# A change to a kernel

A Trainium2 kernel in raw Bass. Each change is traced through the code before it is run; then its result is given, and at the end why.

## The inputs

From the reference program:

~~~python
D_MODEL = 1024
BATCH = 1
SEQ = 256
DEPTH = 2
GRID_W = 64
Q_BLOCK = 128
EPS = 1e-6
A_HEADS = 8
A_KV_HEADS = 2
A_GROUP = A_HEADS // A_KV_HEADS
A_HEAD_DIM = 64
AXIAL_THETA = 10000.0
B_HEADS = 8
B_QK_DIM = 32
B_V_DIM = 2 * B_QK_DIM
B_ROT_DIM = B_QK_DIM // 4
ROPE_THETA = 500000.0
C_HEADS = 8
C_Q_RANK = 384
C_KV_RANK = 256
C_NOPE_DIM = 64
C_ROPE_DIM = 32
C_V_DIM = 64
MLA_THETA = 10000.0
N_BRANCH = 3
BRANCH_W = 512
D_FF = 4 * D_MODEL
A_Q_W = A_HEADS * A_HEAD_DIM
A_KV_W = A_KV_HEADS * A_HEAD_DIM
B_QK_W = B_HEADS * 2 * B_QK_DIM
B_V_W = B_HEADS * B_V_DIM
GATE_W = N_BRANCH * D_MODEL
IN_SIZES = (A_Q_W, A_KV_W, A_KV_W, B_QK_W, B_QK_W, B_V_W, C_Q_RANK, C_KV_RANK, C_ROPE_DIM, GATE_W)
IN_COLS = A_Q_W + 2 * A_KV_W + 2 * B_QK_W + B_V_W + C_Q_RANK + C_KV_RANK + C_ROPE_DIM + GATE_W
D_POOL = D_MODEL // 2
POOL_WINDOWS = (2, 4, 8, 16)
N_POOL_GROUPS = len(POOL_WINDOWS)
POOL_GROUP = D_POOL // N_POOL_GROUPS
D_ATTN = D_MODEL // 2
HEAD_DIM = 64
TOP_K = 2
def setup_inputs(seed=0):
    out = dict(first_inputs(seed))
    for name, value in second_inputs(seed + 1).items():
        if name != "x":
            out[name + "_2"] = value
    return out
def setup_inputs(seed=0):
    import zlib
    import numpy as np
    out = dict(_drawn_inputs(seed))
    spreads = {}
    factors = {'a_q_norm': 8.0, 'a_k_norm': 8.0, 'b_subln': 3.457, 'c_q_norm': 8.0, 'c_kv_norm': 8.0}
    for name, (base, spread) in spreads.items():
        noise = np.random.default_rng([zlib.crc32(name.encode()), seed]).standard_normal(out[name].shape)
        drawn = base * np.exp(spread * noise) if base else spread * noise
        out[name] = __import__('jax').numpy.asarray(drawn.astype(out[name].dtype))
    for name, factor in factors.items():
        out[name] = (out[name] * factor).astype(out[name].dtype)
    return out
~~~

## The kernel

This version passes the check below. Parts that the changes do not touch are left out, as marked.

~~~python
import math
from contextlib import ExitStack
import concourse.bass as bass
import numpy as np
from concourse import mybir
F32 = mybir.dt.float32
F32R = mybir.dt.float32r
U32 = mybir.dt.uint32
ALU = mybir.AluOpType
ACT = mybir.ActivationFunctionType
AX = mybir.AxisListType
D, S, DEPTH, GRID_W, EPS = 1024, 256, 2, 64, 1e-6
P = 128
NTOK = S // P
KD = D // P
A_HEADS, A_KV, A_DIM = 8, 2, 64
B_HEADS, B_QK, B_ROT = 8, 32, 8
C_HEADS, C_QRANK, C_KVRANK, C_NOPE, C_ROPE, C_V = 8, 384, 256, 64, 32, 64
C_DIM = C_NOPE + C_ROPE
HV = 64
HEADS = 8
YW = HEADS * HV
NBR = 3
D_FF, D_FF2, D_FFE, NEXP = 4096, 2816, 3584, 8
POOL_WINDOWS = (2, 4, 8, 16)
PATTERNS = ((128, 1), (512, 4), (2048, 16))
W = 512
OA_Q, OA_K, OA_V = 0, 512, 640
OB_Q, OB_K, OB_V = 768, 1280, 1792
OC_Q, OC_KV, OC_KR = 2304, 2688, 2944
MIX_W = 2976
GATE_W = NBR * D
# ... lines 33 to 41 left out
ROPE_W = 2 * (64 + B_ROT + C_ROPE)
TAB_W = P + NTOK * ROPE_W + P
BIG_W = 2 * NTOK * S + NTOK * len(POOL_WINDOWS) * S + 2 * P
def rope_rows(pos, dim, theta):
    inv = np.float32(theta) ** (-np.arange(0, dim, 2, dtype=np.float32) / np.float32(dim))
    ang = pos.astype(np.float32)[:, None] * inv[None, :].astype(np.float32)
    c, s = np.cos(ang), np.sin(ang)
    return np.concatenate([c, c], 1), np.concatenate([-s, s], 1)
def make_tables():
# ... lines 51 to 55 left out
    iota = np.tile(np.arange(P), (P, 1))
    small = np.concatenate([np.eye(P), rope, iota], 1).astype(np.float32)
    d = t[:, None] - t[None, :]
    count = sum(((d >= 0) & (d % dil == 0) & (d <= win)).astype(np.float32) for win, dil in PATTERNS)
# ... lines 60 to 68 left out
    return small, big
def columns(w, rows, c0, width, k0=0, per=4):
    for k in range(0, rows, per * P):
        n = min(per * P, rows - k) // P
        yield (lambda r, k=k, n=n: w(r, k0 + k, n * P, c0, width).rearrange("(c p) n -> p c n", p=P), n, width)
def at_layer(w, rows):
    flat = w.rearrange("l r n -> (l r) n")
    def get(layer, k, n, c0, width):
        if isinstance(layer, int):
            return flat[layer * rows + k:layer * rows + k + n, c0:c0 + width]
        return flat[bass.ds(layer * rows + k, n), c0:c0 + width]
    return get
def ffn_steps(groups, gated):
    up = ("gate", "up") if gated else ("up",)
    for g in range(groups + 1):
        for n, kind in enumerate(up):
            if g < groups:
                yield kind, g, 0
                if n == 0 and g:
                    yield "turn", g - 1, 0
                yield kind, g, 1
# ... lines 90 to 92 left out
            if g:
                if gated:
                    yield "down", g - 1, n
                else:
                    yield "down", g - 1, 0
                    yield "down", g - 1, 1
FF1_STEPS = list(ffn_steps(D_FF // W, False))
FF2_STEPS = list(ffn_steps(-(-D_FF2 // W), True))
FFE_STEPS = list(ffn_steps(D_FFE // W, True))
TILE_STEPS = ("gate", "up", "down")
def ffn_tiles(steps, gate, up, down, hidden):
    for kind, g, k in steps:
        w = min(W, hidden - g * W)
        if kind in ("gate", "up"):
            yield from columns(gate if kind == "gate" else up, D // 2, g * W, w, k0=k * D // 2)
        elif kind == "down":
            yield from columns(down, w, k * W, W, k0=g * W)
RAW, RAW_E, SPLIT = 3, 6, 2
CREDIT = {"lo": RAW, "used": SPLIT, "fA": NTOK, "fB": NTOK, "fC": NTOK, "xn": 1, "fG": 1}
TURNS1 = [("ln1", 4), ("cc", 4), ("qa", 2), ("ka", 2), ("qb", 2), ("kb", 2), ("pa", 8), ("pb", 8),
          ("qc", 4), ("kc", 4), ("pc", 8), ("y", 6), ("mrg", 4), ("ln2", 4), ("ff", 16)]
TURNS2 = [("mix", 4), ("dt", 2), ("q2", 2), ("k2", 2), ("p2", 8), ("y2", 4), ("ffn", 4), ("ff", 12)]
TURNS3 = TURNS2[:-1] + [("rt", 1), ("place", 1)]
TURNSE = [("take", 2), ("give", 1), ("ff", 7)]
def starts(turns):
    out, at = {}, 0
    for name, n in turns:
        out[name] = at
        at += n
    return out, at
STEP_LAYER1 = 68
STEP_EXPERT = 3
PLAIN = ("qa", "ka", "qb", "kb", "pa", "pb", "qc", "kc", "pc", "q2", "k2", "p2", "rt", "place",
         "give")
def rises(tiles, turns, a, b, c, norms, powers, banks, branches, preps=0, relu=0):
    return dict(fG=0, lo=tiles, used=tiles, hi=tiles, tp=starts(turns)[1],
                th=sum(n for name, n in turns if name not in PLAIN), fA=NTOK * a, fB=NTOK * b, fC=NTOK * c, xn=NTOK * norms, pw=powers, sb=banks, br=branches, prep=preps, relu=relu)
R1 = rises(72, TURNS1, 20, 13, 1, 2, 10, 32, 3, 4, 16)
RF = rises(0, [], 0, 0, 0, 1, 2, 0, 0)
R2 = rises(49, TURNS2, 16, 4, 1, 2, 8, 8, 1)
R3 = rises(13, TURNS3, 4, 3, 0, 2, 8, 8, 1)
RE = rises(42, TURNSE, 0, 0, 1, 0, 0, 0, 0)
RE.update(fA=7, fB=7, fG=4)
class Span:
    def __init__(self, turns, rise, base, turn=0, tiles=(), ring=RAW, first=0):
        self.start, self.turn, self.rise, self.base = starts(turns)[0], turn, rise, base
        self.tiles, self.ring, self.first = tiles, ring, first
    def value(self, fixed, rise):
        return self.turn * rise + fixed if rise else fixed
    def at(self, name, k):
        return self.value(self.base[name] + CREDIT.get(name, 0) + k, self.rise[name])
    def bank(self, k):
        return (self.base["tp"] + k) % 2
    def empty(self, k):
        return self.value((self.base["tp"] + k) // 2 + 1, self.rise["tp"] // 2)
    def turned(self, k):
        return self.value((self.base["tp"] + k) // 2 + 2, self.rise["tp"] // 2)
    def landed(self, j):
        return self.value(16 * ((self.tile(j) - self.first) // self.ring + 1), 16 * (self.rise["lo"] // self.ring))
    def buffer(self, j):
        return (self.tile(j) - self.first) % self.ring
    def tile(self, j):
        return self.base["lo"] + j
def after(base, rise, rounds=1):
    return {k: base[k] + rise[k] * rounds for k in rise}
BASE1 = {k: 0 for k in R1}
BASEF = after(BASE1, R1, DEPTH)
BASE2 = after(BASEF, RF)
BASE3 = after(BASE2, R2)
BASEE = after(BASE3, R3)
def build(nc, a, out):
    ctx = ExitStack()
    with ctx:
        def sb(name, shape, dt=F32):
            return ctx.enter_context(nc.sbuf_tensor(name, shape, dt))
        def sem(name):
            return ctx.enter_context(nc.semaphore(name))
        x_sb = sb("x_res", [P, NTOK, D])
        hT = sb("hT", [P, 2, 16, S], F32R)
        work = sb("work", [P, 20288])
        raw = sb("raw", [P, RAW, 4 * W])
        whi = sb("w_high", [P, SPLIT, 4 * W], F32R)
        wlo = sb("w_low", [P, SPLIT, 4 * W], F32R)
        gains = sb("gains", [P, G2_W])
        tab = sb("tables", [P, TAB_W])
        probs = sb("probs", [P, 4, NTOK, S])
        probsT = sb("probsT", [P, 2, NTOK, S])
        scr = sb("scratch", [P, W])
        negmax = sb("negmax", [P, 32, NTOK])
        rowsum = sb("rowsum", [P, 32, NTOK])
        rinv = sb("rinv", [P, 32, NTOK])
        meansq = sb("meansq", [P, 2, 16])
        rstd = sb("rstd", [P, 2, 16])
        neghalf = sb("neghalf", [P, 16])
        lam = sb("lam", [P, 8])
# ... lines 188 to 196 left out
        psum = ctx.enter_context(nc.psum_tensor("acc", [P, 8, W], F32))
        SETS = {"A": (0, 1), "B": (2, 3), "C": (4, 5)}
        TB = (6, 7)
        def region(at, *shape):
            n = int(np.prod(shape))
            v = work[:, at:at + n]
            return v if len(shape) == 1 else v.rearrange("p (a b) -> p a b", a=shape[0])
# ... lines 204 to 218 left out
        count = big[:, 0:NTOK * S].rearrange("p (a b) -> p a b", a=NTOK)
# ... lines 220 to 234 left out
        s_hi, s_lo, s_used = sem("w_high_ready"), sem("w_low_ready"), sem("w_tile_used")
# ... lines 236 to 257 left out
        WIN_W = [W] * 5 + [MIX_W - 5 * W] + [W] * 6
# ... lines 259 to 262 left out
        T_UQ = len(tiles1)
        UQ_W = (W, 256)
        for g in range(2):
            tiles1 += columns(uq, C_QRANK, g * W, UQ_W[g])
        T_UKV = len(tiles1)
        for g in range(2):
            tiles1 += columns(ukv, C_KVRANK, g * W, W, per=1)
        T_BR = len(tiles1)
# ... lines 271 to 273 left out
        T_OUT = len(tiles1)
        for h in range(2):
            tiles1 += columns(w_o, D, h * W, W)
        T_FF = len(tiles1)
        tiles1 += ffn_tiles(FF1_STEPS, None, ff1, ff2, D_FF)
        assert len(tiles1) == R1["lo"]
# ... lines 280 to 285 left out
        T_POOL = len(mixer2)
# ... lines 287 to 293 left out
        tiles3 = fix(mixer2, 1)
        assert len(tiles2) == R2["lo"] and len(tiles3) == R3["lo"], (len(tiles2), len(tiles3))
        wge, wue, wde = (at_layer(a[n].rearrange("m e r c -> (m e) r c"), r) for n, r in (
            ("moe_wg_2", D), ("moe_wu_2", D), ("moe_wd_2", D_FFE)))
        tilese = list(ffn_tiles(FFE_STEPS, wge, wue, wde, D_FFE))
        assert len(tilese) == RE["lo"]
        span1 = lambda r: Span(TURNS1, R1, BASE1, r, tiles1)
        spanf = Span([], RF, BASEF)
        span2 = Span(TURNS2, R2, BASE2, 0, tiles2)
        span3 = Span(TURNS3, R3, BASE3, 0, tiles3)
        spane = lambda r: Span(TURNSE, RE, BASEE, r, tilese, RAW_E, BASEE["lo"])
        spang = Span([], RF, BASEE)
        raws = [raw[:, b] for b in range(RAW)]
        raws_e = raws + [region(4 * W * b, 4 * W) for b in range(RAW_E - RAW)]
        def raw_of(m, j):
            b = m.buffer(j)
            return (raws_e[b], s_rawe[b]) if m.ring == RAW_E else (raws[b], s_raw[b])
        def rounds(eng, body):
            eng.wait_ge(s_rounds, 1)
            with eng.Fori(0, NEXP) as e:
                n = eng.value_load(rounds_i[0:1, 0, bass.ds(e, 1)], min_val=1, max_val=2)
                before = eng.value_load(rounds_i[0:1, 1, bass.ds(e, 1)], min_val=0, max_val=2 * NEXP)
                with eng.Fori(0, n) as b:
                    body(spane(before + b), e)
        block = ctx.enter_context(nc.Block())
        @block.sync
        def _(sp):
            sp.sem_inc(s_lo, RAW)
            sp.sem_inc(s_xn, 1)
            sp.dma_start(x_sb[:], a["x"][0].rearrange("(i p) d -> p i d", p=P)).then_inc(s_in, 16)
            sp.dma_start(tab[:], a["tables"]).then_inc(s_in, 16)
            sp.dma_start(w_route[:], a["w_router_2"][0].rearrange("(c p) e -> p c e", p=P)).then_inc(s_wr, 16)
            def load(m, r, j0, j1):
                for j in range(j0, j1):
                    src, n, w = m.tiles[j]
                    buf, landed = raw_of(m, j)
                    sp.wait_ge(s_lo, m.at("lo", j + 1 - m.ring))
                    sp.dma_start(buf[:, 0:n * w].rearrange("p (c n) -> p c n", c=n), src(r)).then_inc(landed, 16)
            def gain(cols, src, done):
                sp.dma_start(gains[:, cols[0]:cols[1]], src.partition_broadcast(P)).then_inc(done, 16)
            with sp.Fori(0, DEPTH) as r:
                m = span1(r)
                sp.wait_ge(s_xn, m.at("xn", 0))
                gain((0, G1_W), a["gains1"][bass.ds(r, 1), :].rearrange("a n -> (a n)"), s_gain)
                load(m, r, 0, len(tiles1))
            sp.wait_ge(s_xn, spanf.at("xn", 0))
            gain((2 * D, 3 * D), a["final_g"], s_gain2)
            gain((0, 2 * D), a["gains2"][0, 0:2 * D], s_gain2)
            sp.dma_start(big, a["big"]).then_inc(s_big, 16)
            load(span2, 0, 0, RAW)
            sp.wait_ge(s_xn, span2.at("xn", 0))
            gain((2 * D, 3 * D), a["gains2"][0, 2 * D:3 * D], s_gain2)
            load(span2, 0, RAW, T_FF2 + RAW)
            sp.wait_ge(s_xn, span3.at("xn", 0))
            gain((0, 3 * D), a["gains2"][1, :], s_gain2)
            load(span2, 0, T_FF2 + RAW, len(tiles2))
            load(span3, 0, 0, len(tiles3))
            sp.wait_ge(s_xn, spang.at("xn", 0))
            gain((0, D), a["final_norm_2"], s_gain2)
            rounds(sp, lambda m, e: load(m, e, 0, len(tilese)))
            sp.wait_ge(s_xn, spang.at("xn", NTOK))
            sp.dma_start(out[0].rearrange("(i p) d -> p i d", p=P), xn).then_inc(s_out, 16)
            sp.wait_ge(s_out, 16)
        @block.gpsimd
        def _(pool):
            nc.gpsimd.memset(neghalf[:], -0.5).then_inc(s_const, 1)
            nc.gpsimd.memset(meansq[:], 1.0).then_inc(s_const, 1)
            pool.wait_ge(s_const, 2)
            with pool.Fori(0, (BASEE["pw"] + RF["pw"]) // 2) as r:
                for b in range(2):
                    pool.wait_ge(s_pow_in, 2 * r + (b + 1))
                    nc.gpsimd.tensor_tensor(rstd[:, b], meansq[:, b], neghalf[:], ALU.pow).then_inc(s_pow, 1)
        @block.scalar
        def _(act):
            def high(m, j):
                t = m.tile(j)
                n, w = m.tiles[j][1:]
                buf, landed = raw_of(m, j)
                act.wait_ge(landed, m.landed(j))
                act.wait_ge(s_used, m.at("used", j + 1 - SPLIT))
                nc.scalar.activation(whi[:, t % SPLIT, 0:n * w], buf[:, 0:n * w], ACT.Copy)\
                  .then_inc(s_hi, 1)
            def ahead(m, j):
                if j + 1 < len(m.tiles):
                    high(m, j + 1)
            def turned_high(m, k, view, blocks, cols):
                b = m.bank(k)
                act.wait_ge(s_tp, m.at("tp", k + 1))
                src = psum[:, TB[b], 0:blocks * cols].rearrange("p (c t) -> p c t", c=blocks)
                nc.scalar.activation(view, src, ACT.Copy).then_inc(s_thi, 1)
            def normed_high(m, stage):
                for n in range(4):
                    i, c = n // 2, n % 2
                    turned_high(m, m.start[stage] + n, hT[:, 0, 4 * c:4 * c + 4, i * P:(i + 1) * P], 4, P)
            def plain_turn(m, k, dst, parts, blocks, cols, scale):
                b = m.bank(k)
                act.wait_ge(s_tp, m.at("tp", k + 1))
                src = psum[0:parts, TB[b], 0:blocks * cols].rearrange("p (c t) -> p c t", c=blocks)
                nc.scalar.activation(dst, src, ACT.Copy, scale=scale).then_inc(s_tf[b], 1)
            def softmax_exp(m, n):
                act.wait_ge(s_nm, m.at("sb", n + 1))
                for i in range(NTOK):
                    ins = nc.scalar.activation(probs[:, n % 4, i], psum[:, n % 4, i * S:(i + 1) * S], ACT.Exp,
                                               bias=negmax[:, n, i:i + 1], accum_out=rowsum[:, n, i:i + 1])
                ins.then_inc(s_pr, 1)
            def evac(m, key, j, dst, w, func=ACT.Copy):
                act.wait_ge(s_used, m.at("used", j + 1))
                for i in range(NTOK):
                    ins = nc.scalar.activation(dst(i), psum[:, SETS[key][i], 0:w], func)
                    ins.then_inc(s_free[key], 1)
            def ffn(m, steps, j, hidden, a0):
                use, turn, gated = a0, m.start["ff"], steps is not FF1_STEPS
                for kind, g, k in steps:
# ... lines 407 to 410 left out
                    elif kind in ("act_up", "act_gate"):
                        if kind == "act_gate":
                            evac(m, "A", j - 1, lambda i: ff_s[:, i, 0:w], w, ACT.Silu)
                        elif not gated:
                            act.wait_ge(s_used, m.at("used", j))
                            for i in range(NTOK):
                                nc.scalar.activation(ff_s[:, i, 0:w], psum[:, SETS["A"][i], 0:w], ACT.Relu)\
                                  .then_inc(s_relu, 1)
                        use += 1
                    elif kind == "turn":
                        c = 8 + 4 * (g % 2)
                        for i in range(NTOK):
                            turned_high(m, turn, hT[:, 0, c:c + w // P, i * P:(i + 1) * P], w // P, P)
                            turn += 1
            act.sem_inc(s_used, SPLIT)
            with act.Fori(0, DEPTH) as r:
                m = span1(r)
                high(m, 0)
                normed_high(m, "ln1")
                act.wait_ge(s_lam, r + 1)
                nc.scalar.activation(lam[:, 2:4], lam[:, 0:2], ACT.Exp).then_inc(s_lame, 1)
                for g in range(12):
                    ahead(m, 2 * g)
                    ahead(m, 2 * g + 1)
                    key, w = "AB"[g % 2], WIN_W[g]
                    if g < 6:
                        evac(m, key, 2 * g + 1, lambda i: mix[:, i, WIN_0[g]:WIN_0[g] + w], w)
                    else:
                        evac(m, key, 2 * g + 1, lambda i: gts[:, i, (g - 6) * W:(g - 5) * W], w, ACT.Sigmoid)
                for i in range(NTOK):
                    turned_high(m, m.start["cc"] + 2 * i, hT[:, 0, 0:3, i * P:(i + 1) * P], 3, P)
                    turned_high(m, m.start["cc"] + 2 * i + 1, hT[:, 0, 3:5, i * P:(i + 1) * P], 2, P)
                for g in range(2):
                    ahead(m, T_UQ + g)
                    evac(m, "AB"[g], T_UQ + g, lambda i: q_c[:, i, g * W:g * W + UQ_W[g]], UQ_W[g])
                for g in range(2):
                    ahead(m, T_UKV + 2 * g)
                    ahead(m, T_UKV + 2 * g + 1)
                    key = "AB"[g]
                    act.wait_ge(s_used, m.at("used", T_UKV + 2 * g + 2))
                    for i in range(NTOK):
                        src = psum[:, SETS[key][i], :].rearrange("p (h e) -> p h e", h=4)
                        kd = k_c[:, i].rearrange("p (h e) -> p h e", h=8)[:, 4 * g:4 * g + 4, 0:C_NOPE]
                        vd = v_c[:, i].rearrange("p (h e) -> p h e", h=8)[:, 4 * g:4 * g + 4, :]
                        nc.scalar.activation(kd, src[:, :, 0:C_NOPE], ACT.Copy)
                        nc.scalar.activation(vd, src[:, :, C_NOPE:], ACT.Copy).then_inc(s_free[key], 1)
                for i in range(NTOK):
                    plain_turn(m, m.start["qa"] + i, qT_a[:, :, i * P:(i + 1) * P], P, 4, P, A_DIM ** -0.5)
# ... lines 459 to 466 left out
                for h in range(B_HEADS + 1):
# ... lines 468 to 470 left out
                    if h:
                        b = m.bank(m.start["pb"] + h - 1)
                        act.wait_ge(s_tp, m.at("tp", m.start["pb"] + h))
                        nc.scalar.activation(probsT[:, (h - 1) % 2], psum[:, TB[b]].rearrange(
                            "p (c t) -> p c t", c=2), ACT.Copy).then_inc(s_tf[b], 1)
                for stage, dst, scale in (("qc", qT_c, C_DIM ** -0.5), ("kc", kT_c, 1.0)):
                    for n in range(4):
# ... lines 478 to 492 left out
            def mixer2_act(m):
# ... lines 494 to 506 left out
                for n in range(8):
                    act.wait_ge(s_nm, m.at("sb", n + 1))
                    for i in range(NTOK):
                        ins = nc.scalar.activation(probs[:, n % 4, i], probs[:, n % 4, i], ACT.Exp,
# ... lines 511 to 520 left out
            mixer2_act(span3)
            act.wait_ge(s_rt, 1)
            nc.scalar.activation(route[:, 24:26], route[:, 16:18], ACT.Exp).then_inc(s_rte, 1)
            def expert(m, e):
                high(m, 0)
                for n in range(2):
                    turned_high(m, m.start["take"] + n, hT[:, 0, 4 * n:4 * n + 4, 0:P], 4, P)
                plain_turn(m, m.start["give"], give, P, 2, P, 1.0)
                j, turn = 0, m.start["ff"]
                for kind, g, k in FFE_STEPS:
                    if kind in TILE_STEPS:
                        ahead(m, j)
                        j += 1
                        if kind == "down" and g == D_FFE // W - 1:
                            act.wait_ge(s_used, m.at("used", j))
                            nc.scalar.activation(y_e[:, k * W:(k + 1) * W], psum[:, 2 + k], ACT.Copy)\
                              .then_inc(s_free["C"], 1)
                    elif kind == "act_gate":
                        act.wait_ge(s_used, m.at("used", j))
                        nc.scalar.activation(ff_s[:, 0], psum[:, 0], ACT.Silu).then_inc(s_free["A"], 1)
                    elif kind == "turn":
                        c = 8 + 4 * (g % 2)
                        turned_high(m, turn, hT[:, 0, c:c + 4, 0:P], 4, P)
                        turn += 1
            rounds(act, expert)
        @block.vector
        def _(dve):
            chain = {"base": 0, "n": 0, "rise": 0}
            powers = [0]
            def link(m, ins):
                chain["n"] += 1
                ins.then_inc(s_step, 1)
                fixed = chain["base"] + chain["n"]
                dve.wait_ge(s_step, m.turn * chain["rise"] + fixed if chain["rise"] else fixed)
            def low(m, j):
                t = m.tile(j)
                n, w = m.tiles[j][1:]
                hi = whi[:, t % SPLIT, 0:n * w].bitcast(F32)
                dve.wait_ge(s_hi, m.at("hi", j + 1))
                nc.vector.tensor_tensor(wlo[:, t % SPLIT, 0:n * w], raw_of(m, j)[0][:, 0:n * w], hi, ALU.subtract)\
                  .then_inc(s_lo, 1)
            def ahead(m, j):
                if j + 1 < len(m.tiles):
                    low(m, j + 1)
            split_turns = [0]
            def turned_low(m, k, chunks, cols, blocks, width):
                b = m.bank(k)
                split_turns[0] += 1
                dve.wait_ge(s_thi, m.at("th", split_turns[0]))
                src = psum[:, TB[b], 0:blocks * width].rearrange("p (c t) -> p c t", c=blocks)
                nc.vector.tensor_tensor(hT[:, 1, chunks, cols], src, hT[:, 0, chunks, cols].bitcast(F32),
                                        ALU.subtract).then_inc(s_tf[b], 1)
            def quarter_low(m, stage):
                for n in range(4):
                    i, c = n // 2, n % 2
                    turned_low(m, m.start[stage] + n, slice(4 * c, 4 * c + 4), slice(i * P, (i + 1) * P), 4, P)
            def slot(m):
                return meansq[:, (m.base["pw"] + powers[0]) % 2]
            def power(m, ins):
                r = rstd[:, (m.base["pw"] + powers[0]) % 2]
                powers[0] += 1
                ins.then_inc(s_pow_in, 1)
                dve.wait_ge(s_pow, m.at("pw", powers[0]))
                return r
            def rms(m, src, gain, dst, junk, n, part=None):
                r = power(m, nc.vector.tensor_tensor_reduce(out=junk, in0=src, in1=src, scale=1.0 / n, scalar=EPS,
                                                            op0=ALU.mult, op1=ALU.add, accum_out=slot(m)[:, 0:1]))
                return nc.vector.scalar_tensor_tensor(out=dst, in0=src, scalar=r[:, 0:1], in1=gain,
                                                      op0=ALU.mult, op1=ALU.mult)
            def norm(m, g0, dst):
                for i in range(NTOK):
                    rms(m, x_sb[:, i], gains[:, g0:g0 + D], dst[:, i], xn[:, i], D).then_inc(s_xn, 1)
            def over(v, h):
                return v.unsqueeze(1).broadcast_to([P, h, v.shape[-1]])
            def each(v, n):
                return v.unsqueeze(2).broadcast_to([P, v.shape[-1], n])
            def heads(v, h):
                return v.rearrange("p (h e) -> p h e", h=h)
            def rotate(m, src, dst, cos, sin, axes, u, v):
# ... lines 600 to 614 left out
                return u, v
            def accumulate(m, key, use, half, j):
                dve.wait_ge(s_used, m.at("used", j + 1))
                for i in range(NTOK):
                    xs = x_sb[:, i, half * W:(half + 1) * W]
                    nc.vector.tensor_tensor(xs, psum[:, SETS[key][i]], xs, ALU.add).then_inc(s_free[key], 1)
                dve.wait_ge(s_free[key], m.at("f" + key, NTOK * (use + 1)))
            def ffn(m, steps, j, hidden, a0):
                use, turn, gated = a0, m.start["ff"], steps is not FF1_STEPS
                relu = 0
                for kind, g, k in steps:
# ... lines 626 to 631 left out
                    elif kind == "act_up":
                        dve.wait_ge(s_used, m.at("used", j))
                        for i in range(NTOK):
                            ps = psum[:, SETS["A"][i], 0:w]
# ... lines 636 to 649 left out
            def row_max(m, n):
                dve.wait_ge(s_sc, m.at("sb", n + 1))
                nc.vector.tensor_reduce(negmax[:, n], psum[:, n % 4].rearrange("p (i k) -> p i k", i=NTOK),
                                        AX.X, ALU.max, negate=True).then_inc(s_nm, 1)
            def turned_probs(m, k, h):
                b = m.bank(k)
                dve.wait_ge(s_tp, m.at("tp", k + 1))
                nc.vector.tensor_copy(probsT[:, h % 2], psum[:, TB[b]].rearrange("p (c t) -> p c t", c=2))\
                  .then_inc(s_tf[b], 1)
            def softmax_heads(m, n0, stage):
                for h in range(3):
                    row_max(m, n0 + h)
                for h in range(HEADS):
                    turned_probs(m, m.start[stage] + h, h)
                    if h + 3 < HEADS:
                        row_max(m, n0 + h + 3)
            def divide(m, n0, branch, dst):
                link(m, nc.vector.reciprocal(rinv[:, n0:n0 + HEADS], rowsum[:, n0:n0 + HEADS]))
                dve.wait_ge(s_o, m.at("br", branch + 1))
                for i in range(NTOK):
                    ins = nc.vector.tensor_tensor(heads(dst(i), HEADS), heads(psum[:, SETS["C"][i]], HEADS),
                                                  each(rinv[:, n0:n0 + HEADS, i], HV), ALU.mult)
                ins.then_inc(s_y, 1)
            def table(i, at, w):
                return rope[:, i, at:at + w]
# ... lines 675 to 712 left out
            def prep_b(m, i):
                v = heads(mix[:, i, OB_Q:OB_V], 4 * B_HEADS)[:, :, 0:B_ROT]
                u, w = rotate(m, v, None, table(i, 128, 8), table(i, 136, 8), 1, scr[:, 0:256], scr[:, 256:512])
                ins = nc.vector.tensor_tensor(v, u, w, ALU.add)
                if i == NTOK - 1:
                    ins.then_inc(s_prep, 1)
                else:
                    link(m, ins)
            def prep_c(m):
                for i in range(NTOK):
                    cos, sin = table(i, 144, 32), table(i, 176, 32)
                    q = heads(q_c[:, i], C_HEADS)[:, :, C_NOPE:]
                    u, v = rotate(m, q, None, cos, sin, 1, scr[:, 0:256], scr[:, 256:512])
                    link(m, nc.vector.tensor_tensor(q, u, v, ALU.add))
                    k = heads(mix[:, i, OC_KR:MIX_W], 1)
                    u, v = rotate(m, k, None, cos, sin, 1, scr[:, 0:256], scr[:, 256:512])
                    link(m, nc.vector.tensor_tensor(k, u, v, ALU.add))
                    ins = nc.vector.tensor_copy(heads(k_c[:, i], C_HEADS)[:, :, C_NOPE:],
                                                over(mix[:, i, OC_KR:MIX_W], C_HEADS))
                ins.then_inc(s_prep, 1)
# ... lines 733 to 779 left out
            with dve.Fori(0, DEPTH) as r:
# ... lines 781 to 826 left out
                for n in range(NBR):
                    for h in range(2):
                        key, use = "AB"[h], 8 + n
                        ahead(m, T_BR + 2 * n + h)
                        dve.wait_ge(s_used, m.at("used", T_BR + 2 * n + h + 1))
                        for i in range(NTOK):
                            mg = merged[:, i, h * W:(h + 1) * W]
# ... lines 834 to 862 left out
            def mixer2(m, gains_in, ffn_gain_in):
# ... lines 864 to 874 left out
                def masked_max(n):
                    dve.wait_ge(s_sc, m.at("sb", n + 1))
                    link(m, nc.vector.tensor_tensor(probs[:, n % 4], psum[:, n % 4].rearrange(
                        "p (i k) -> p i k", i=NTOK), mask, ALU.add))
                    nc.vector.tensor_reduce(negmax[:, n], probs[:, n % 4], AX.X, ALU.max, negate=True)\
                      .then_inc(s_nm, 1)
                def counted(n):
                    dve.wait_ge(s_pr, m.at("sb", n + 1))
                    for i in range(NTOK):
                        ins = nc.vector.tensor_tensor_reduce(
                            out=probs[:, n % 4, i], in0=probs[:, n % 4, i], in1=count[:, i], scale=1.0, scalar=0.0,
                            op0=ALU.mult, op1=ALU.add, accum_out=rowsum[:, n, i:i + 1])
                    ins.then_inc(s_pw, 1)
# ... lines 888 to 897 left out
                divide(m, 0, 0, lambda i: o_2[:, i])
                dve.wait_ge(s_y, YS + 1 if m is span2 else YS + 2)
                for i in range(NTOK):
                    rms(m, z_2[:, i], gains[:, G2["pool"][0]:G2["pool"][1]], z_2[:, i], scr[:], W)
# ... lines 902 to 911 left out
            YS = DEPTH * NBR
# ... lines 913 to 966 left out
            def expert(m, e):
                chain["n"] = split_turns[0] = 0
                column = lambda v: v[:, bass.ds(e, 1), :].rearrange("p a i -> p (a i)")
                nc.vector.tensor_copy(gate_c[:], column(gate_e))
                link(m, nc.vector.tensor_copy(place_c[:], column(place_e)))
                link(m, nc.vector.tensor_scalar(place_c[:], place_c[:], -float(P), None, ALU.add))
                for i in range(NTOK):
                    ins = nc.vector.tensor_scalar(sel[:, i], iota, place_c[:, i:i + 1], None, ALU.is_equal)
                ins.then_inc(s_sel, 1)
                for i in range(NTOK):
                    ins = nc.vector.tensor_scalar(sel_w[:, i], iota, place_c[:, i:i + 1], gate_c[:, i:i + 1],
                                                  ALU.is_equal, ALU.mult)
                ins.then_inc(s_sel, 1)
                link(m, nc.vector.tensor_copy(column(place_e), place_c[:]))
                low(m, 0)
                for n in range(2):
                    turned_low(m, m.start["take"] + n, slice(4 * n, 4 * n + 4), slice(0, P), 4, P)
                j, turn = 0, m.start["ff"]
                for kind, g, k in FFE_STEPS:
                    if kind in TILE_STEPS:
                        ahead(m, j)
                        j += 1
                    elif kind == "act_up":
                        dve.wait_ge(s_used, m.at("used", j))
                        nc.vector.tensor_tensor(ff_a[:, 0], psum[:, 1], ff_s[:, 0], ALU.mult)\
                          .then_inc(s_free["B"], 1)
                    elif kind == "turn":
                        c = 8 + 4 * (g % 2)
                        turned_low(m, turn, slice(c, c + 4), slice(0, P), 4, P)
                        turn += 1
                for half in range(2):
                    dve.wait_ge(s_back, m.turn * 2 + (half + 1))
                    for i in range(NTOK):
                        xs = x_sb[:, i, half * W:(half + 1) * W]
                        nc.vector.tensor_tensor(xs, psum[:, SETS["C"][i]], xs, ALU.add).then_inc(s_given, 1)
                dve.wait_ge(s_given, m.at("fG", 4))
                assert chain["n"] == STEP_EXPERT, chain
# ... lines 1004 to 1009 left out
        def _(pe):
            for key in "ABC":
                pe.sem_inc(s_free[key], NTOK)
            for b in range(2):
                pe.sem_inc(s_tf[b], 1)
            pe.sem_inc(s_given, 1)
            pe.wait_ge(s_in, 32)
            def turn(m, k, blocks):
                b = m.bank(k)
                pe.wait_ge(s_tf[b], m.empty(k))
                for n, src in enumerate(blocks):
                    c = src.shape[-1]
                    ins = nc.tensor.transpose(psum[0:c, TB[b], n * P:(n + 1) * P], src, ident)
                ins.then_inc(s_tp, 1)
            def turned(m, k0, n):
                for k in range(max(k0, k0 + n - 2), k0 + n):
                    pe.wait_ge(s_tf[m.bank(k)], m.turned(k))
            def parts(v, n, w=P):
                return [v[:, k * w:(k + 1) * w] for k in range(n)]
            def free(m, key, use):
                pe.wait_ge(s_free[key], m.at("f" + key, NTOK * use))
            def group(m, j, ntiles, key, use, chunk=0, per=4):
                free(m, key, use)
                for k in range(ntiles):
                    product(m, j + k, key, chunk + per * k, k == 0, k == ntiles - 1)
            def product(m, j, key, chunk, first, last):
                t, (_, n, w) = m.tile(j) % SPLIT, m.tiles[j]
                pe.wait_ge(s_lo, m.at("lo", j + 1))
                for i in range(NTOK):
                    o = psum[:, SETS[key][i], 0:w]
                    for c in range(n):
                        hh, hl = (hT[:, k, chunk + c, i * P:(i + 1) * P] for k in range(2))
                        wh, wl = (t_[:, t, c * w:(c + 1) * w] for t_ in (whi, wlo))
                        nc.tensor.matmul(o, hh, wh, start=first and c == 0, stop=False)
                        nc.tensor.matmul(o, hh, wl, start=False, stop=False)
                        ins = nc.tensor.matmul(o, hl, wh, start=False, stop=last and c == n - 1)
                ins.then_inc(s_used, 1)
            def norm_turns(m, stage):
                for i in range(NTOK):
                    pe.wait_ge(s_xn, m.at("xn", {"ln1": 0, "mix": 0}.get(stage, NTOK) + i + 1))
                    for c in range(2):
                        turn(m, m.start[stage] + 2 * i + c, parts(xn[:, i, c * W:(c + 1) * W], 4))
                turned(m, m.start[stage], 4)
            def scores(m, n, q, k):
                if n >= 4:
                    pe.wait_ge(s_pr, m.at("sb", n - 3))
                for i in range(NTOK):
                    ins = nc.tensor.matmul(psum[:, n % 4, i * S:(i + 1) * S], q[:, i * P:(i + 1) * P], k,
                                           start=True, stop=True)
                ins.then_inc(s_sc, 1)
            def probs_turn(m, k, n):
                turn(m, k, [probs[:, n % 4, i, kb * P:(kb + 1) * P] for kb in range(2) for i in range(NTOK)])
            def values(m, k, h, v, done):
                pe.wait_ge(s_tf[m.bank(k)], m.turned(k))
                for i in range(NTOK):
                    for kb in range(2):
                        ins = nc.tensor.matmul(psum[:, SETS["C"][i], h * HV:(h + 1) * HV],
                                               probsT[:, h % 2, kb, i * P:(i + 1) * P], v(kb),
                                               start=kb == 0, stop=kb == 1)
                if done:
                    ins.then_inc(s_o, 1)
            def attend(m, n0, stage, q, k, v, per, ready):
# ... lines 1072 to 1083 left out
                values(m, m.start[stage] + HEADS - 1, HEADS - 1, v(HEADS - 1), True)
            def ffn(m, steps, j, hidden, a0, b0, c0):
                use, turns = a0, m.start["ff"]
                last = -(-hidden // W) - 1
# ... lines 1088 to 1172 left out
            def mixer2(m, n):
# ... lines 1174 to 1179 left out
                for t in range(2):
                    b = m.bank(m.start["dt"] + t)
                    pe.wait_ge(s_tf[b], m.empty(m.start["dt"] + t))
                    for g in range(2):
                        for i in range(NTOK):
                            c = (2 * t + g) * P
                            ins = nc.tensor.matmul(psum[:, TB[b], g * S:(g + 1) * S], mix2[:, i, c:c + P],
                                                   poolT[:, i, 2 * t + g], start=i == 0, stop=i == 1)
                    ins.then_inc(s_tp, 1)
                turned(m, m.start["dt"], 2)
                pe.wait_ge(s_lo, m.at("lo", T_POOL + 1))
                w_buf = m.tile(T_POOL) % SPLIT
                for i in range(NTOK):
                    for g in range(4):
                        o = psum[:, SETS["A"][i], g * P:(g + 1) * P]
                        hh, hl = (hT[:, k, 8 + g, i * P:(i + 1) * P] for k in range(2))
                        wh, wl = (t_[:, w_buf, g * P:(g + 1) * P] for t_ in (whi, wlo))
                        nc.tensor.matmul(o, hh, wh, start=True, stop=False)
                        nc.tensor.matmul(o, hh, wl, start=False, stop=False)
                        ins = nc.tensor.matmul(o, hl, wh, start=False, stop=True)
                ins.then_inc(s_used, 1)
                for stage, o in (("q2", W), ("k2", 2 * W)):
                    for i in range(NTOK):
                        turn(m, m.start[stage] + i, parts(mix2[:, i, o:], 4))
                turned(m, m.start["q2"], 4)
                for key, use in (("A", 3), ("B", 2), ("C", 0)):
                    free(m, key, use)
                hp = lambda h: slice(64 * (h % 2), 64 * (h % 2) + 64)
                attend(m, 0, "p2", lambda h, b: qT_2[hp(h), h // 2], lambda h, b: kT_2[hp(h), h // 2],
                       lambda h: lambda kb: mix2[:, kb, 3 * W + HV * h:3 * W + HV * (h + 1)],
                       1, lambda h: (s_pw, DEPTH * B_HEADS + n * HEADS + h + 1))
                pe.wait_ge(s_mrg, DEPTH + n + 1)
                for i in range(NTOK):
# ... lines 1213 to 1221 left out
            m = span3
            b = m.bank(m.start["rt"])
            pe.wait_ge(s_wr, 16)
            pe.wait_ge(s_tf[b], m.empty(m.start["rt"]))
            for i in range(NTOK):
                for c in range(KD):
                    for k in range(2):
                        ins = nc.tensor.matmul(psum[:, TB[b], i * NEXP:(i + 1) * NEXP],
                                               hT[:, k, c, i * P:(i + 1) * P].bitcast(F32), w_route[:, c],
                                               start=c == 0 and k == 0, stop=c == KD - 1 and k == 1)
            ins.then_inc(s_tp, 1)
            b = m.bank(m.start["place"])
            pe.wait_ge(s_member, 1)
            pe.wait_ge(s_tf[b], m.empty(m.start["place"]))
            for n, terms in enumerate((((earlier, 0),), ((ones, 0), (earlier, 1)), ((ones, 0), (ones, 1)))):
                for k, (before, i) in enumerate(terms):
                    ins = nc.tensor.matmul(psum[:, TB[b], n * NEXP:(n + 1) * NEXP], before, member[:, i],
                                           start=k == 0, stop=k == len(terms) - 1)
            ins.then_inc(s_tp, 1)
            def slots(m, j, bank, chunk, first, last):
                t, (_, n, w) = m.tile(j) % SPLIT, m.tiles[j]
                pe.wait_ge(s_lo, m.at("lo", j + 1))
                for c in range(n):
                    hh, hl = (hT[:, k, chunk + c, 0:P] for k in range(2))
                    wh, wl = (t_[:, t, c * w:(c + 1) * w] for t_ in (whi, wlo))
                    nc.tensor.matmul(psum[:, bank], hh, wh, start=first and c == 0, stop=False)
                    nc.tensor.matmul(psum[:, bank], hh, wl, start=False, stop=False)
                    ins = nc.tensor.matmul(psum[:, bank], hl, wh, start=False, stop=last and c == n - 1)
                ins.then_inc(s_used, 1)
            def expert(m, e):
                pe.wait_ge(s_sel, m.turn * 2 + 1)
                for n in range(2):
                    b = m.bank(m.start["take"] + n)
                    pe.wait_ge(s_tf[b], m.empty(m.start["take"] + n))
                    for c in range(4):
                        f = (4 * n + c) * P
                        for i in range(NTOK):
                            ins = nc.tensor.matmul(psum[:, TB[b], c * P:(c + 1) * P], xn[:, i, f:f + P], sel[:, i],
                                                   start=i == 0, stop=i == NTOK - 1)
                    ins.then_inc(s_tp, 1)
                pe.wait_ge(s_sel, m.turn * 2 + 2)
                turn(m, m.start["give"], [sel_w[:, i] for i in range(NTOK)])
                turned(m, m.start["take"], 2)
                j, turns, last = 0, m.start["ff"], D_FFE // W - 1
                for kind, g, k in FFE_STEPS:
                    if kind in ("gate", "up"):
                        if k == 0:
                            key = "AB"[kind == "up"]
                            pe.wait_ge(s_free[key], m.at("f" + key, g))
                        slots(m, j, int(kind == "up"), 4 * k, k == 0, k == 1)
                        j += 1
                    elif kind == "turn":
                        pe.wait_ge(s_free["B"], m.at("fB", g + 1))
                        turn(m, turns, parts(ff_a[:, 0], 4))
                        turns += 1
                    elif kind == "down":
                        if g == 0 and k == 0:
                            pe.wait_ge(s_free["C"], m.at("fC", 0))
                        if k == 0:
                            pe.wait_ge(s_tf[m.bank(turns - 1)], m.turned(turns - 1))
                        slots(m, j, 2 + k, 8 + 4 * (g % 2), g == 0, g == last)
                        j += 1
                pe.wait_ge(s_tf[m.bank(m.start["give"])], m.turned(m.start["give"]))
                for half in range(2):
                    pe.wait_ge(s_free["C"], m.at("fC", half + 1))
                    pe.wait_ge(s_given, m.at("fG", 2 * half))
                    for i in range(NTOK):
                        ins = nc.tensor.matmul(psum[:, SETS["C"][i]], give[:, i], y_e[:, half * W:(half + 1) * W],
                                               start=True, stop=True)
                    ins.then_inc(s_back, 1)
            rounds(pe, expert)
DIRECT = ["x", "w_in", "c_w_uq", "c_w_ukv", "w_branch", "w_out", "w_ff1", "w_ff2", "final_g", "w_in_2", "w_pool_2",
          "w_out_2", "ffn_wg_2", "ffn_wu_2", "ffn_wd_2", "w_router_2", "moe_wg_2", "moe_wu_2", "moe_wd_2",
          "final_norm_2"]
def kernel(**inputs):
# ... lines 1297 to 1308 left out
    args = {n: nc.dram_tensor(f"in_{n}", v.shape, mybir.dt.from_np(v.dtype), kind="ExternalInput").ap()
            for n, v in arrays.items()}
    out = nc.dram_tensor("out_0", (1, S, D), F32, kind="ExternalOutput").ap()
# ... lines 1312 to 1315 left out
~~~

## The check

Each version is built for the chip and then run in the instruction-level simulator with its race detector on. The run must end, and the outputs must be finite and agree with the reference within bounds. A version can fail by a data race, a semaphore race, a deadlock, NaN or inf, wrong values, a read of memory that it has not written, or a refusal by the build. The simulator fills memory that was never written with NaN and refuses most reads of bytes that still belong to an earlier tile.

## Change 1, to the kernel above

~~~diff
--- before.py
+++ after.py
@@ -107,7 +107,12 @@
             yield from columns(gate if kind == "gate" else up, D // 2, g * W, w, k0=k * D // 2)
         elif kind == "down":
             yield from columns(down, w, k * W, W, k0=g * W)
+def halves(n):
+    if n == 1:
+        return [(0, 0, 1, 2)]
+    return [(0, 0, -(-n // 2), 1), (1, -(-n // 2), n, 1)]
 RAW, RAW_E, SPLIT = 3, 6, 2
+HALVED = ("lo", "hi", "used")
 CREDIT = {"lo": RAW, "used": SPLIT, "fA": NTOK, "fB": NTOK, "fC": NTOK, "xn": 1, "fG": 1}
 TURNS1 = [("ln1", 4), ("cc", 4), ("qa", 2), ("ka", 2), ("qb", 2), ("kb", 2), ("pa", 8), ("pb", 8),
           ("qc", 4), ("kc", 4), ("pc", 8), ("y", 6), ("mrg", 4), ("ln2", 4), ("ff", 16)]
@@ -139,8 +144,9 @@
         self.tiles, self.ring, self.first = tiles, ring, first
     def value(self, fixed, rise):
         return self.turn * rise + fixed if rise else fixed
-    def at(self, name, k):
-        return self.value(self.base[name] + CREDIT.get(name, 0) + k, self.rise[name])
+    def at(self, name, k, part=0):
+        n = 2 if name in HALVED else 1
+        return self.value(n * (self.base[name] + CREDIT.get(name, 0) + k) + part, n * self.rise[name])
     def bank(self, k):
         return (self.base["tp"] + k) % 2
     def empty(self, k):
@@ -318,7 +324,7 @@
         block = ctx.enter_context(nc.Block())
         @block.sync
         def _(sp):
-            sp.sem_inc(s_lo, RAW)
+            sp.sem_inc(s_lo, 2 * RAW)
             sp.sem_inc(s_xn, 1)
             sp.dma_start(x_sb[:], a["x"][0].rearrange("(i p) d -> p i d", p=P)).then_inc(s_in, 16)
             sp.dma_start(tab[:], a["tables"]).then_inc(s_in, 16)
@@ -370,9 +376,10 @@
                 n, w = m.tiles[j][1:]
                 buf, landed = raw_of(m, j)
                 act.wait_ge(landed, m.landed(j))
-                act.wait_ge(s_used, m.at("used", j + 1 - SPLIT))
-                nc.scalar.activation(whi[:, t % SPLIT, 0:n * w], buf[:, 0:n * w], ACT.Copy)\
-                  .then_inc(s_hi, 1)
+                for half, c0, c1, count in halves(n):
+                    act.wait_ge(s_used, m.at("used", j - SPLIT, half + count))
+                    cols = slice(c0 * w, c1 * w)
+                    nc.scalar.activation(whi[:, t % SPLIT, cols], buf[:, cols], ACT.Copy).then_inc(s_hi, count)
             def ahead(m, j):
                 if j + 1 < len(m.tiles):
                     high(m, j + 1)
@@ -422,7 +429,7 @@
                         for i in range(NTOK):
                             turned_high(m, turn, hT[:, 0, c:c + w // P, i * P:(i + 1) * P], w // P, P)
                             turn += 1
-            act.sem_inc(s_used, SPLIT)
+            act.sem_inc(s_used, 2 * SPLIT)
             with act.Fori(0, DEPTH) as r:
                 m = span1(r)
                 high(m, 0)
@@ -555,10 +562,11 @@
             def low(m, j):
                 t = m.tile(j)
                 n, w = m.tiles[j][1:]
-                hi = whi[:, t % SPLIT, 0:n * w].bitcast(F32)
-                dve.wait_ge(s_hi, m.at("hi", j + 1))
-                nc.vector.tensor_tensor(wlo[:, t % SPLIT, 0:n * w], raw_of(m, j)[0][:, 0:n * w], hi, ALU.subtract)\
-                  .then_inc(s_lo, 1)
+                for half, c0, c1, count in halves(n):
+                    cols = slice(c0 * w, c1 * w)
+                    dve.wait_ge(s_hi, m.at("hi", j, half + count))
+                    nc.vector.tensor_tensor(wlo[:, t % SPLIT, cols], raw_of(m, j)[0][:, cols],
+                                            whi[:, t % SPLIT, cols].bitcast(F32), ALU.subtract).then_inc(s_lo, count)
             def ahead(m, j):
                 if j + 1 < len(m.tiles):
                     low(m, j + 1)
@@ -1034,16 +1042,17 @@
                     product(m, j + k, key, chunk + per * k, k == 0, k == ntiles - 1)
             def product(m, j, key, chunk, first, last):
                 t, (_, n, w) = m.tile(j) % SPLIT, m.tiles[j]
-                pe.wait_ge(s_lo, m.at("lo", j + 1))
-                for i in range(NTOK):
-                    o = psum[:, SETS[key][i], 0:w]
-                    for c in range(n):
-                        hh, hl = (hT[:, k, chunk + c, i * P:(i + 1) * P] for k in range(2))
-                        wh, wl = (t_[:, t, c * w:(c + 1) * w] for t_ in (whi, wlo))
-                        nc.tensor.matmul(o, hh, wh, start=first and c == 0, stop=False)
-                        nc.tensor.matmul(o, hh, wl, start=False, stop=False)
-                        ins = nc.tensor.matmul(o, hl, wh, start=False, stop=last and c == n - 1)
-                ins.then_inc(s_used, 1)
+                for half, c0, c1, count in halves(n):
+                    pe.wait_ge(s_lo, m.at("lo", j, half + count))
+                    for i in range(NTOK):
+                        o = psum[:, SETS[key][i], 0:w]
+                        for c in range(c0, c1):
+                            hh, hl = (hT[:, k, chunk + c, i * P:(i + 1) * P] for k in range(2))
+                            wh, wl = (t_[:, t, c * w:(c + 1) * w] for t_ in (whi, wlo))
+                            nc.tensor.matmul(o, hh, wh, start=first and c == 0, stop=False)
+                            nc.tensor.matmul(o, hh, wl, start=False, stop=False)
+                            ins = nc.tensor.matmul(o, hl, wh, start=False, stop=last and c == n - 1)
+                    ins.then_inc(s_used, count)
             def norm_turns(m, stage):
                 for i in range(NTOK):
                     pe.wait_ge(s_xn, m.at("xn", {"ln1": 0, "mix": 0}.get(stage, NTOK) + i + 1))
@@ -1197,7 +1206,7 @@
                         nc.tensor.matmul(o, hh, wh, start=True, stop=False)
                         nc.tensor.matmul(o, hh, wl, start=False, stop=False)
                         ins = nc.tensor.matmul(o, hl, wh, start=False, stop=True)
-                ins.then_inc(s_used, 1)
+                ins.then_inc(s_used, 2)
                 for stage, o in (("q2", W), ("k2", 2 * W)):
                     for i in range(NTOK):
                         turn(m, m.start[stage] + i, parts(mix2[:, i, o:], 4))
@@ -1240,14 +1249,15 @@
             ins.then_inc(s_tp, 1)
             def slots(m, j, bank, chunk, first, last):
                 t, (_, n, w) = m.tile(j) % SPLIT, m.tiles[j]
-                pe.wait_ge(s_lo, m.at("lo", j + 1))
-                for c in range(n):
-                    hh, hl = (hT[:, k, chunk + c, 0:P] for k in range(2))
-                    wh, wl = (t_[:, t, c * w:(c + 1) * w] for t_ in (whi, wlo))
-                    nc.tensor.matmul(psum[:, bank], hh, wh, start=first and c == 0, stop=False)
-                    nc.tensor.matmul(psum[:, bank], hh, wl, start=False, stop=False)
-                    ins = nc.tensor.matmul(psum[:, bank], hl, wh, start=False, stop=last and c == n - 1)
-                ins.then_inc(s_used, 1)
+                for half, c0, c1, count in halves(n):
+                    pe.wait_ge(s_lo, m.at("lo", j, half + count))
+                    for c in range(c0, c1):
+                        hh, hl = (hT[:, k, chunk + c, 0:P] for k in range(2))
+                        wh, wl = (t_[:, t, c * w:(c + 1) * w] for t_ in (whi, wlo))
+                        nc.tensor.matmul(psum[:, bank], hh, wh, start=first and c == 0, stop=False)
+                        nc.tensor.matmul(psum[:, bank], hh, wl, start=False, stop=False)
+                        ins = nc.tensor.matmul(psum[:, bank], hl, wh, start=False, stop=last and c == n - 1)
+                    ins.then_inc(s_used, count)
             def expert(m, e):
                 pe.wait_ge(s_sel, m.turn * 2 + 1)
                 for n in range(2):
~~~

### Trace

1. Hunks in order.
   - `halves(n)` is new. It yields (0,0,1,2) for n=1, else two chunk ranges with count 1 each. `HALVED` lists lo, hi and used.
   - `Span.at` doubles base, credit, k and rise for those three names and gains `part`.
   - SP seeds `s_lo` with 6 instead of 3.
   - `high` (ACT): two waits on `s_used`, two writes of `whi` column ranges, two increments of `s_hi`.
   - ACT seeds `s_used` with 4 instead of 2.
   - `low` (DVE): two waits on `s_hi`, two writes of `wlo`, two increments of `s_lo`.
   - `product` (PE): per half, a wait on `s_lo`, matmuls into the two banks of `SETS[key]`, and an increment of `s_used`.
   - The pool product in PE `mixer2` increments `s_used` by 2.
   - `slots` (PE, experts) is halved in the same way.

2. Do the doubled counts agree for unchanged waiters? `evac` waits `m.at("used", j + 1)`. For layer 0, tile 1 that is 2·(0+2+2)=8. The seed of 4 plus two whole tiles at 2 each gives 8. SP's `load` for tile 3 waits `m.at("lo", 1)` = 2·(3+1) = 8, which is seed 6 plus 2 for the whole of tile 0. In the expert ring, `m.at("lo", j + 1 - 6)` is 2·(base+3+j−5), which equals the seed 6 plus both halves of every tile through j−6. In layer 1 the rise doubles to 144, which is 72 tiles at 2. The closing fact is that every tile adds exactly 2, whether by 1+1 or by count 2.

3. The half-valued waits. `low`, tile 0: `m.at("hi", 0, 1)` = 1, then 2, and `high` adds 1 and 1. `product`, tile 0: `m.at("lo", 0, 1)` = 2·3+1 = 7, then 8; DVE lifts 6 to 7 and 8. For n=1, half+count = 2, so the wait is for the full tile. `landed` and `buffer` use `base["lo"]` directly and are not doubled, which suits DMA counts of 16 per tile. Each of `s_hi`, `s_lo` and `s_used` has one incrementing engine after its seed, in that engine's order, so no two increments compete.

4. Could the new nesting break accumulation? Bank `SETS[key][0]` receives chunks 0–1, then bank 1 does, then both receive chunks 2–3. `start=first and c == 0` fires once per bank, in half 0; `stop` falls on c=n−1. The PSUM page of the Trainium skill states that a `first_mm` matmul clears bits only in its own 2 KiB bank, so interleaving two banks does not cut a sum. The operands keep their shapes and dtypes and only column ranges shrink. Legality is unchanged.

5. The seed increments: SP's 6 on `s_lo` and ACT's 4 on `s_used` come before their engines' loops, as before. The pool product waits `m.at("lo", T_POOL + 1)`, the whole tile, then releases 2, which suits both halves of the next user of that slot.

6. Now reuse of a `whi` slot. `high(t)` half 0 waits `m.at("used", j - SPLIT, 1)` = 2·(t+2−2)+1 = 2t+1. The seed of 4 plus all tiles below t−2 gives 4+2(t−2) = 2t, so 2t+1 means only that half 0 of tile t−2 is done. Half 1 of t−2 may still be read. Is half 0 of tile t always inside half 0 of tile t−2? The boundary is `-(-n // 2) * w`, which depends on each tile's own n and w.

7. Equal shapes first. Tiles 0 and 2: n=4, w=512, boundary column 1024 for both. Half 0 is 0:1024 and half 1 is 1024:2048, so they are disjoint. Tile 10 against tile 8: tile 10 has `WIN_W[5] = MIX_W - 5 * W` = 2976−2560 = 416, boundary 832, inside 1024. Its half 1, 832:1664, waits for the whole of tile 8. The wide-to-narrow direction holds.

8. Narrow to wide: tile 12 against tile 10. `for g in range(12)` with `evac(m, key, 2 * g + 1, ...)` gives two tiles per group; 1024 rows at four chunks of 128 makes n=4. The tile-list lines themselves are left out, but `WIN_W` and `evac` fix this arrangement. Tile 10 (g=5) has w=416, and PE half 1 reads `t_[:, 0, c * w:(c + 1) * w]` for c=2,3, that is columns 832:1664 of slot 0. Tile 12 (g=6) has w=512, slot 12%2=0, half 0 columns 0:1024. The overlap is 832:1024.

9. What orders ACT's write of tile 12 half 0 after PE's reads of tile 10 half 1? Its waits are `landed` and `s_used >= 25`. The value 25 is reached by the last matmul of tile 10 half 0 (4+20+1). PE then goes on to half 1 for i=0 and i=1, twelve matmuls, and raises 26 only after them.

   Another ACT wait might cover it. `high(12)` is issued by `ahead(m, 11)` in g=5, ahead of that group's `evac`. The latest earlier waits are `evac` for g=4, `m.at("used", 10)` = 24, and `high(11)` half 1, `m.at("used", 9, 2)` = 24. None reaches 26.

   The landing of tile 12 depends on `low(9)` through `s_lo`, and `low(9)` does not depend on tile 10's matmuls. The overview page of the Trainium skill says engines run in parallel and synchronize only through semaphores. So the write of `whi[:, 0, 832:1024]` is unordered with PE's reads of the same bytes.

10. DVE repeats it. `low(12)` half 0 waits only for ACT's first half of tile 12, then writes `wlo[:, 0, 0:1024]`, while tile 10 half 1 reads `wl` at 832:1664. DVE has no wait on `s_used` in `low`, and its order rests wholly on the `s_hi` chain, which carries 25 and not 26. The fault persists here.

11. Other size changes, briefly. Uq tile 25: n=3, w=256, boundary 512; tile 27 is a ukv tile with n=1, whose count 2 waits for all of tile 25, so it closes. In the second FFN the last group's gate and up tiles have w=2816−2560=256, n=4, boundary 512, against neighbours with boundary 1024; the exact step order is partly left out, and the earlier fault makes it unnecessary. Expert tiles all have n=4, w=512, so they match.

12. Weighing: the counts balance, so a deadlock is not expected, and no build rule is touched. The unordered overlap at tile 12 occurs in the first layer, on every schedule, with no edge from PE's half 1 to either writer. Damaged weights could also give wrong values, but the race detector should speak first. The forecast is a data race on `whi`, with `wlo` behind it.

Verdict before the run: it fails with a data race (chance of passing: 4 in 100).

### Result

The version failed with a data race.

~~~text
RaceCondition: Single-core race (core 0)
WRITE(w_high) without proper synchronization with prior op READ(w_high) which is DVE instruction #37, but this WRITE is only synchronized with DVE instructions through #36.
Prior Instruction I-3528 : DVE TensorTensor wait:S[w_high_ready]>=R[DVE_tmp_3525] out=[dt.float32r@w_low_set+832:[[4096, 128], [1, 832]]] in=[dt.float32@raw_set+2880:[[6144, 128], [1, 832]], dt.float32@w_high_set+832:[[4096, 128], [1, 832]]] op=AluOpType.subtract  update:S[w_low_ready]++1
Current Instruction I-1359 : ACT Activation wait:S[w_tile_used]>=R[Activation_tmp_1356] out=[dt.float32r@w_high_set:[[4096, 128], [1, 1024]]] in=[dt.float32@raw_set:[[6144, 128], [1, 1024]], 0, 1, 0] func=ActivationFunctionType.Copy  update:S[w_high_ready]++1
~~~

## Trying a fix

Steps 8 to 10 found this fault. Here DVE #37 is `low(10)`'s second half, reading `w_high` 832:1664; ACT's I-1359 writes tile 12's 0:1024 after count 25. Half-tile release is safe only between equal shapes, so `high` must otherwise await the whole earlier tile.

~~~diff
--- before.py
+++ after.py
@@ -378,5 +378,6 @@
                 act.wait_ge(landed, m.landed(j))
                 for half, c0, c1, count in halves(n):
-                    act.wait_ge(s_used, m.at("used", j - SPLIT, half + count))
+                    same = j >= SPLIT and m.tiles[j - SPLIT][1:] == m.tiles[j][1:]
+                    act.wait_ge(s_used, m.at("used", j - SPLIT, half + count if same else 2))
                     cols = slice(c0 * w, c1 * w)
                     nc.scalar.activation(whi[:, t % SPLIT, cols], buf[:, cols], ACT.Copy).then_inc(s_hi, count)
~~~

Tile 12 now waits for 26, after PE's last read of tile 10, which follows `low(10)`; `low(12)` inherits that order. The rule also covers the 256-wide, three-chunk and pool tiles, and each span's first two tiles. Whole-tile waits match the older kernel's, so a deadlock is unlikely, and equal shapes keep the half release. The main risk is a second fault in left-out lines. Chance of passing: 88 in 100.

The patched version passed the check.

The run confirms that whole-tile waits between unlike shapes remove the race; the patched version was not run on a chip. It cures the fault but over-orders some pairs. "Half-tile release is safe only between equal shapes" is false: step 7's wide-to-narrow pair was safe. "Equal shapes keep the half release" fails where `j >= SPLIT` is false. Starting half 1 of every tile at one fixed column of `whi` and `wlo`, with every reader indexed to match, would avoid both losses.

## Why change 1 failed

The rule, from the code: a wait for half 0 alone protects a slot if the bytes then written stay clear of half 1 of the slot's previous tile. Before the change, `m.at("used", j + 1 - SPLIT)` waited for that whole tile.

A chip would be exposed too: the Trainium skill's architecture page says engines synchronize only through semaphores and calls unsynced access a real hazard. Damage on a chip was not run.

The trace in hindsight. Steps 6, 8 and 9 decided it, and they hold. Step 9 took PE's reads of `whi` as the victim; the message names DVE's read in `low(10)`, which the same wait leaves open.

The PE pair and step 10's `wlo` pair are not in the message, but follow from the printed waits. DVE waits in left-out lines could bear on the `wlo` pair. In the patched version both writers follow tile 10's last matmul, because `low(12)` waits for `high(12)`.

Step 8 rested partly on left-out tile-list lines, and the message's 832 settles that width.

To carry over. When a slot's release is split into halves, check that half 0 of each tile stays clear of the bytes of half 1 of the tile before it in that slot, or waits for the whole of that tile, especially where a narrow tile is followed by a wider one. Check every reader of the slot, the engine that subtracts from it as well as the matmuls.
